# Early scratch tensors that share SBUF with the q/k tiles, and a ScalarE copy in the start-up sequence

A Trainium2 kernel in raw Bass, reviewed for correctness before it was run.

## The reference

~~~python
import math
import jax, jax.numpy as jnp
from jax import lax
import numpy as np
D_MODEL = 2048
BATCH = 1
SEQ = 256
DEPTH = 2
CHUNK = 64
HEAD_DIM = 64
ROPE_THETA = 10000.0
EPS = 1e-6
NEG_INF = -1e30
A_HEADS = 8
A_BACK = 8
REL_CLIP = 128
A_WIDTH = A_HEADS * HEAD_DIM
B_HEADS = 16
B_KV_HEADS = 2
B_GROUP = B_HEADS // B_KV_HEADS
WINDOW = 128
B_BACK = WINDOW // CHUNK - 1
B_WIDTH = B_HEADS * HEAD_DIM
B_KV_WIDTH = B_KV_HEADS * HEAD_DIM
C_HEADS = 4
C_DIM = HEAD_DIM
C_VDIM = 2 * HEAD_DIM
C_WIDTH = C_HEADS * C_VDIM
Q_BLOCK = 128
MIX_WIDTH = A_WIDTH + B_WIDTH + C_WIDTH
IN_COLS = [A_WIDTH, A_WIDTH, A_WIDTH, B_WIDTH, B_KV_WIDTH, B_KV_WIDTH, C_WIDTH, C_WIDTH, C_WIDTH]
IN_WIDTH = sum(IN_COLS)
D_FF = 4 * D_MODEL
kernel_name = "hybrid_chunk_streaming_encoder"
def rmsnorm(x, g):
    xf = x.astype(jnp.float32)
    y = xf * lax.rsqrt(jnp.mean(xf * xf, axis=-1, keepdims=True) + EPS)
    return (y * g.astype(jnp.float32)).astype(x.dtype)
def rope_tables(seq, dtype):
    inv_freq = 1.0 / (ROPE_THETA ** (jnp.arange(0, HEAD_DIM, 2, dtype=jnp.float32) / HEAD_DIM))
    ang = jnp.arange(seq, dtype=jnp.float32)[:, None] * inv_freq[None, :]
    ang = jnp.concatenate([ang, ang], axis=-1)
    return jnp.cos(ang).astype(dtype), jnp.sin(ang).astype(dtype)
def apply_rope(x, cos, sin):
    shape = (1, x.shape[1]) + (1,) * (x.ndim - 3) + (x.shape[-1],)
    c, s = cos.reshape(shape), sin.reshape(shape)
    half = x.shape[-1] // 2
    rot = jnp.concatenate([-x[..., half:], x[..., :half]], axis=-1)
    return x * c + rot * s
def chunk_band(t, n_back):
    b, s, h, d = t.shape
    nc = s // CHUNK
    tc = t.reshape(b, nc, CHUNK, h, d)
    pad = jnp.pad(tc, ((0, 0), (n_back, 0), (0, 0), (0, 0), (0, 0)))
    return jnp.concatenate([pad[:, j:j + nc] for j in range(n_back + 1)], axis=2)
def band_valid(nc, n_back):
    c = jnp.arange(nc)[:, None]
    j = jnp.arange(n_back + 1)[None, :]
    return jnp.repeat((c - n_back + j) >= 0, CHUNK, axis=1)
def mixer_chunked_relbias(q, k, v, q_g, k_g, rel_bias):
    b, s, h, d = q.shape
    nc = s // CHUNK
    q = rmsnorm(q, q_g)
    k = rmsnorm(k, k_g)
    qc = q.reshape(b, nc, CHUNK, h, d)
    kb = chunk_band(k, A_BACK)
    vb = chunk_band(v, A_BACK)
    scores = jnp.einsum('bnqhd,bnkhd->bnhqk', qc, kb).astype(jnp.float32) * (d ** -0.5)
    band_len = (A_BACK + 1) * CHUNK
    rel = (A_BACK * CHUNK + jnp.arange(CHUNK))[:, None] - jnp.arange(band_len)[None, :]
    idx = jnp.clip(rel, -REL_CLIP, REL_CLIP) + REL_CLIP
    scores = scores + rel_bias.astype(jnp.float32)[:, idx][None, None]
    valid = band_valid(nc, A_BACK)
    scores = jnp.where(valid[None, :, None, None, :], scores, NEG_INF)
    p = jax.nn.softmax(scores, axis=-1)
    out = jnp.einsum('bnhqk,bnkhd->bnqhd', p.astype(v.dtype), vb)
    return out.reshape(b, s, h * d)
def mixer_swa_sinks(q, k, v, q_g, k_g, sinks, cos, sin):
    b, s, h, d = q.shape
    nc = s // CHUNK
    q = apply_rope(rmsnorm(q, q_g), cos, sin)
    k = apply_rope(rmsnorm(k, k_g), cos, sin)
    qc = q.reshape(b, nc, CHUNK, B_KV_HEADS, B_GROUP, d)
    kb = chunk_band(k, B_BACK)
    vb = chunk_band(v, B_BACK)
    scores = jnp.einsum('bnqhgd,bnjhd->bnhgqj', qc, kb).astype(jnp.float32) * (d ** -0.5)
    valid = band_valid(nc, B_BACK)
    scores = jnp.where(valid[None, :, None, None, None, :], scores, NEG_INF)
    sink = jnp.broadcast_to(
        sinks.astype(jnp.float32).reshape(1, 1, B_KV_HEADS, B_GROUP, 1, 1),
        scores.shape[:-1] + (1,))
    p = jax.nn.softmax(jnp.concatenate([scores, sink], axis=-1), axis=-1)[..., :-1]
    out = jnp.einsum('bnhgqj,bnjhd->bnqhgd', p.astype(v.dtype), vb)
    return out.reshape(b, s, h * d)
def mixer_diff(q, k, v, q_g, k_g, lq1, lk1, lq2, lk2, subln_g, lam_init, cos, sin):
    b, s = q.shape[0], q.shape[1]
    q = apply_rope(rmsnorm(q, q_g), cos, sin)
    k = apply_rope(rmsnorm(k, k_g), cos, sin)
    lam = (jnp.exp(jnp.sum(lq1.astype(jnp.float32) * lk1.astype(jnp.float32)))
           - jnp.exp(jnp.sum(lq2.astype(jnp.float32) * lk2.astype(jnp.float32))) + lam_init)
    outs = []
    for i in range(s // Q_BLOCK):
        kend = (i + 1) * Q_BLOCK
        qi = q[:, i * Q_BLOCK:kend]
        ki = k[:, :kend]
        vi = v[:, :kend]
        scores = jnp.einsum('bqhpd,bkhpd->bhpqk', qi, ki).astype(jnp.float32) * (C_DIM ** -0.5)
        q_chunk = (i * Q_BLOCK + jnp.arange(Q_BLOCK)) // CHUNK
        k_chunk = jnp.arange(kend) // CHUNK
        allowed = k_chunk[None, :] <= q_chunk[:, None]
        scores = jnp.where(allowed[None, None, None], scores, NEG_INF)
        p = jax.nn.softmax(scores, axis=-1)
        diff = p[:, :, 0] - lam * p[:, :, 1]
        outs.append(jnp.einsum('bhqk,bkhd->bqhd', diff.astype(v.dtype), vi))
    out = jnp.concatenate(outs, axis=1)
    out = rmsnorm(out, subln_g) * (1.0 - lam_init)
    return out.reshape(b, s, C_WIDTH)
def setup_inputs(seed: int = 0) -> dict:
    key = jax.random.key(seed)
    ks = jax.random.split(key, 20)
    f32 = jnp.float32
    def nrm(k, shape, scale):
        return jax.random.normal(k, shape, f32) * scale
    def gain(k, shape):
        return 1.0 + 0.02 * jax.random.normal(k, shape, f32)
    L = DEPTH
    return {
        "x": jax.random.normal(ks[0], (BATCH, SEQ, D_MODEL), f32),
        "norm1_g": gain(ks[1], (L, D_MODEL)),
        "w_in": nrm(ks[2], (L, D_MODEL, IN_WIDTH), D_MODEL ** -0.5),
        "a_qnorm_g": gain(ks[3], (L, HEAD_DIM)),
        "a_knorm_g": gain(ks[4], (L, HEAD_DIM)),
        "a_rel_bias": nrm(ks[5], (L, A_HEADS, 2 * REL_CLIP + 1), 0.1),
        "b_qnorm_g": gain(ks[6], (L, HEAD_DIM)),
        "b_knorm_g": gain(ks[7], (L, HEAD_DIM)),
        "b_sinks": nrm(ks[8], (L, B_HEADS), 0.5),
        "c_qnorm_g": gain(ks[9], (L, C_DIM)),
        "c_knorm_g": gain(ks[10], (L, C_DIM)),
        "c_lambda_q1": nrm(ks[11], (L, C_DIM), 0.1),
        "c_lambda_k1": nrm(ks[12], (L, C_DIM), 0.1),
        "c_lambda_q2": nrm(ks[13], (L, C_DIM), 0.1),
        "c_lambda_k2": nrm(ks[14], (L, C_DIM), 0.1),
        "c_subln_g": gain(ks[15], (L, C_VDIM)),
        "w_out": nrm(ks[16], (L, MIX_WIDTH, D_MODEL), MIX_WIDTH ** -0.5),
        "norm2_g": gain(ks[17], (L, D_MODEL)),
        "w_up": nrm(ks[18], (L, D_MODEL, D_FF), D_MODEL ** -0.5),
        "w_down": nrm(ks[19], (L, D_FF, D_MODEL), D_FF ** -0.5),
    }
def reference(x, norm1_g, w_in, a_qnorm_g, a_knorm_g, a_rel_bias, b_qnorm_g, b_knorm_g, b_sinks,
              c_qnorm_g, c_knorm_g, c_lambda_q1, c_lambda_k1, c_lambda_q2, c_lambda_k2, c_subln_g,
              w_out, norm2_g, w_up, w_down):
    b, s, _ = x.shape
    cos, sin = rope_tables(s, x.dtype)
    splits = np.cumsum(IN_COLS)[:-1].tolist()
    for l in range(DEPTH):
        h = rmsnorm(x, norm1_g[l])
        proj = h @ w_in[l]
        aq, ak, av, bq, bk, bv, cq, ck, cv = jnp.split(proj, splits, axis=-1)
        out_a = mixer_chunked_relbias(
            aq.reshape(b, s, A_HEADS, HEAD_DIM), ak.reshape(b, s, A_HEADS, HEAD_DIM),
            av.reshape(b, s, A_HEADS, HEAD_DIM), a_qnorm_g[l], a_knorm_g[l], a_rel_bias[l])
        out_b = mixer_swa_sinks(
            bq.reshape(b, s, B_HEADS, HEAD_DIM), bk.reshape(b, s, B_KV_HEADS, HEAD_DIM),
            bv.reshape(b, s, B_KV_HEADS, HEAD_DIM), b_qnorm_g[l], b_knorm_g[l], b_sinks[l], cos, sin)
        lam_init = 0.8 - 0.6 * math.exp(-0.3 * l)
        out_c = mixer_diff(
            cq.reshape(b, s, C_HEADS, 2, C_DIM), ck.reshape(b, s, C_HEADS, 2, C_DIM),
            cv.reshape(b, s, C_HEADS, C_VDIM), c_qnorm_g[l], c_knorm_g[l],
            c_lambda_q1[l], c_lambda_k1[l], c_lambda_q2[l], c_lambda_k2[l], c_subln_g[l],
            lam_init, cos, sin)
        mixed = jnp.concatenate([out_a, out_b, out_c], axis=-1)
        x = x + mixed @ w_out[l]
        h2 = rmsnorm(x, norm2_g[l])
        x = x + jnp.square(jax.nn.relu(h2 @ w_up[l])) @ w_down[l]
    return x
_drawn_inputs = setup_inputs
def setup_inputs(seed=0):
    import zlib
    import numpy as np
    out = dict(_drawn_inputs(seed))
    spreads = {}
    factors = {'norm1_g': 3.223,
     'a_qnorm_g': 8.0,
     'a_knorm_g': 8.0,
     'a_rel_bias': 6.883,
     'b_qnorm_g': 8.0,
     'b_knorm_g': 8.0,
     'b_sinks': 8.0,
     'c_qnorm_g': 5.85,
     'c_knorm_g': 5.398,
     'c_lambda_q1': 4.092,
     'c_lambda_q2': 3.028,
     'c_lambda_k2': 2.67,
     'c_subln_g': 6.217}
    for name, (base, spread) in spreads.items():
        noise = np.random.default_rng([zlib.crc32(name.encode()), seed]).standard_normal(out[name].shape)
        drawn = base * np.exp(spread * noise) if base else spread * noise
        out[name] = __import__('jax').numpy.asarray(drawn.astype(out[name].dtype))
    for name, factor in factors.items():
        out[name] = (out[name] * factor).astype(out[name].dtype)
    return out
~~~

## The kernel before

This version passed the check below.

Parts that the change does not touch are left out, as marked.

~~~python
from contextlib import ExitStack
import concourse.bass as bass
import numpy as np
from concourse import mybir
F32 = mybir.dt.float32
F32R = mybir.dt.float32r
I32 = mybir.dt.int32
ALU = mybir.AluOpType
ACT = mybir.ActivationFunctionType
AX_X = mybir.AxisListType.X
P = 128
D = 2048
SEQ = 256
DEPTH = 2
CHUNK = 64
HD = 64
EPS = 1e-6
MASKED = -8e30
RT = SEQ // P
KT = D // P
IN_W = 4352
D_FF = 4 * D
CW = 512
REL = 128
RB = 2 * REL + 1
EXT = 384
PROJ = [("Cq", 2816, 512), ("Ck", 3328, 512), ("Cv", 3840, 512), ("Bkv", 2560, 256), ("Bq0", 1536, 512),
        ("Bq1", 2048, 512), ("Aq", 0, 512), ("Ak", 512, 512), ("Av", 1024, 512)]
NPROJ = len(PROJ)
UPC = 8
QK = [0, 1, 3, 4, 5, 6, 7]
ROPED = [0, 1, 3, 4, 5]
PU = NPROJ * UPC
PAIRS_CB, PAIRS_A = [6, 7, 2, 3, 4, 5], [0, 1]
OUT = ([(c, k) for c in (0, 1) for k in PAIRS_CB] + [(c, k) for k in PAIRS_A for c in (0, 1)]
       + [(c, k) for c in (2, 3) for k in PAIRS_CB + PAIRS_A])
OUT_LAST = {c: PU + max(i for i, u in enumerate(OUT) if u[0] == c) for c in range(4)}
UP0 = PU + len(OUT)
LOOP0 = UP0 + 32
LOOPS, LOOP_UNITS = 3, 64
DOWN3 = LOOP0 + LOOPS * LOOP_UNITS
UNITS = DOWN3 + 32
AHEAD = 4
RAWS = 8
FIRST_LOADS = 4
CHUNKS = NPROJ + 4 + 48
EVICTIONS = [(CHUNKS - 1) // 2, CHUNKS // 2]
LOOP_EVICTIONS = 6
SUMMED_UNITS = list(range(55, 83, 2))
VECTOR_SPLITS = UNITS - len(SUMMED_UNITS)
POOL_SCALES = {61: 6, 69: 7}
JOBS = 32
PAIRS = JOBS // 2
PAIR_AT = {**{25 + 4 * h: h for h in range(4)}, **{49 + 2 * n: 4 + n for n in range(8)}, **{71 + 2 * n: 12 + n for n in range(4)}}
EXPS = {s + 1: n for s, n in PAIR_AT.items()}
SCORES_AT = {s - (7 <= n <= 12 or n == 15): n for s, n in PAIR_AT.items()}
COMBINE = {s + 3: n for s, n in PAIR_AT.items() if n < 4}
WEIGHT = {s + (1 if n == 4 else 2): n for s, n in PAIR_AT.items() if n >= 4}
EXPS_FIRST = [s for s, n in EXPS.items() if n == 4]
FILLS = 28
PROBS_T = {**{s + 5: n for s, n in PAIR_AT.items() if n < 4},
           **{s + 3 + m: 2 * n - 4 + m for s, n in PAIR_AT.items() if n >= 4 for m in range(2)}}
VALUES = {s + (7 if n < 4 else 7 if n == 11 else 5): n for s, n in PAIR_AT.items()}
MIXES = len(VALUES)
POST_C = {46: 0, 50: 1}
T_USE = {**{n + 3: ("x1", 5 + n) for n in range(3)}, 14: ("qk", 0, 0), 15: ("qk", 0, 1), 23: ("qk", 1, 0), 24: ("qk", 1, 1),
         39: ("qk", 3, 0), 46: ("qk", 4, 0), 47: ("qk", 4, 1), 53: ("qk", 5, 0), 55: ("qk", 5, 1), 57: ("mixC", 6),
         59: ("qk", 6, 0), 61: ("qk", 6, 1), 65: ("mixC", 7), 67: ("qk", 7, 0), 69: ("qk", 7, 1)}
for _c in range(4):
    for _n in range(2):
        T_USE[OUT_LAST[_c] + 2 + 2 * _n + (3 if _c == 1 else 0)] = ("x2", 2 * _c + _n)
for _c in range(2):
    for _n in range(2):
        T_USE[DOWN3 + 16 + 4 * _c + 3 + 2 + 2 * _n] = ("x1", 2 * _c + _n)
T_USE[DOWN3 + 16 + 8 + 3 + 2] = ("x1", 4)
T_STEPS = sorted(T_USE)
T_NUMBER = {s: n for n, s in enumerate(T_STEPS)}
T_USES = len(T_STEPS)
T_BEFORE = 6
PANEL_STEPS = [s for s in T_STEPS if T_USE[s][0] != "qk"]
PANEL_NUMBER = {s: n for n, s in enumerate(PANEL_STEPS)}
PANELS = len(PANEL_STEPS)
PANELS_BEFORE = 5
PANEL_OF_MIX = {T_USE[s][1]: n for n, s in enumerate(PANEL_STEPS) if T_USE[s][0] == "mixC"}
FIRST_X2 = min(n for n, s in enumerate(PANEL_STEPS) if T_USE[s][0] == "x2")
NORM_AT = {11: (0, 1), 13: (0, 0), 20: (1, 1), 22: (1, 0), 38: (3, 0), 45: (4, 0), 46: (4, 1), 52: (5, 0), 54: (5, 1),
           58: (6, 0), 60: (6, 1), 66: (7, 0), 68: (7, 1)}
NORMS = list(NORM_AT.values())
ROPES = [(0, 0), (1, 0), (3, 0), (3, 1), (4, 0), (4, 1), (5, 0), (5, 1)]
STATS_AT = {8 * c + 7 + 1: c for c in QK}
STATS_EARLY = (56, 64)
EARLY_PANELS = [s for s in PANEL_STEPS if s < UPC]
FIRST_HI = {**{s: [s + 3] for s in range(6)}, 6: [9, 10], 7: [11]}
FIRST_SPLITS = {**{s: [s + 2] for s in range(6)}, 6: [8, 9], 7: [10, 11]}
EXPS_X1, EXPS_X2 = 0, {OUT_LAST[c] + 1: c for c in range(4)}
EXPS_X1_LATE = {DOWN3 + 16 + 4 * c + 4: c for c in range(3)}
G1, G1_NEXT, G2, A_GAIN, SUBLN, NLAM, SINK, NSINK, ONE, PARS = 0, 16, 32, 48, 49, 50, 51, 67, 83, 84
R_G1, R_G2, R_AQ, R_AK, R_SUB, ROWS = 0, 32, 64, 66, 68, 70
C_ID, C_MASK, C_MASKB, C_COS, C_SIN, CONSTS = 0, 128, 384, 640, 704, 768
def sliding(j):
    return 8 <= j < 24
def width(j):
    return 2 * P if sliding(j) else 3 * P
CONST_COS = P
CONST_SIN, CONST_MASK, CONST_MASKB = CONST_COS + 64, CONST_COS + 128, CONST_COS + 132
ON_CHIP = CONST_MASKB + 4
BIG = 3.0e38
def lam_init(layer):
    return 0.8 - 0.6 * float(np.exp(-0.3 * layer))
def vector_splits(n):
    return n - sum(u < n for u in SUMMED_UNITS)
def before(n, parity):
    return (n - 1) // 2 if parity == 0 else n // 2
def encoder(nc, x_in, norm1_g, w_in, a_qnorm_g, a_knorm_g, a_rel_bias, b_qnorm_g, b_knorm_g, b_sinks, c_qnorm_g,
            c_knorm_g, c_lambda_q1, c_lambda_k1, c_lambda_q2, c_lambda_k2, c_subln_g, w_out, norm2_g, w_up, w_down,
            consts, out):
    with ExitStack() as ctx:
        def sb(name, shape, dt=F32):
            return ctx.enter_context(nc.sbuf_tensor(name, shape, dt))
        def sem(name):
            return ctx.enter_context(nc.semaphore(name))
        x = sb("x", [P, RT, D])
        xt_both = sb("xt", [P, KT, 2, SEQ], F32R)
        xt = [xt_both[:, :, h, :] for h in range(2)]
        ht = [sb(f"ht_{h}", [P, KT, SEQ], F32R) for h in ("hi", "lo")]
        raw_ring = sb("raw_ring", [P, RAWS, 2, CW])
        w_hi = sb("w_hi", [P, AHEAD, 2, CW], F32R)
        w_lo = sb("w_lo", [P, AHEAD, 2, CW], F32R)
        head_in = sb("head_in", [P, RT * CW])
        head_sq = sb("head_sq", [P, RT * CW])
        mlp_t = [head_in, head_sq]
        qk_t = [sb(f"qk_t{i}", [P, 4, SEQ]) for i in range(3)]
        kb_t = sb("kb_t", [P, 2, SEQ])
        v_ca = sb("v_ca", [P, RT, CW])
        v_b = sb("v_b", [P, RT, P])
        v_mid = sb("v_mid", [P, P])
        probs = sb("probs", [P, 4, 3 * P])
        probs_t = sb("probs_t", [P, 3, 3 * P])
        rows = probs_t[0:ROWS, 0, 0:P]
        junk = probs_t[:, :, :].rearrange("p s n -> p (s n)")[:, P:P + CW]
        mixed = sb("mixed", [P, RT, CW])
        panel = sb("panel", [P, 2, 2, SEQ])
        bias_t = sb("bias_t", [P, 8, SEQ])
        const = sb("const", [P, ON_CHIP])
        gains = sb("gains", [P, DEPTH, 4, HD])
        rope_c = sb("rope_c", [P, 4, RT, HD])
        rope_s = sb("rope_s", [P, 4, RT, HD])
        par = sb("par", [P, DEPTH, PARS])
        cur = sb("cur", [P, PARS])
        x_sums = sb("x_sums", [P, 2, RT, 4])
        lam = sb("lam", [P, 2 * DEPTH])
        neg_max = sb("neg_max", [P, JOBS, RT])
        sums = sb("sums", [P, JOBS, RT])
        sink_e = sb("sink_e", [P, 16, RT])
        small = sb("small", [P, 9, 16])
        minus_half = small[:, 1, :]
        rel_rows = kb_t[0:DEPTH * 8, :, :].rearrange("p g q -> p (g q)")
        lam_in = mixed[:, 0, :]
        rstd = sb("rstd", [P, 2, RT])
        psum = ctx.enter_context(nc.psum_tensor("psum", [P, 8, CW], F32))
        ps_t, acc = psum[:, 1, :], psum[:, 2:6, :]
        ps_s, ps_p, ps_v = [psum[:, 6, 0:3 * P], psum[:, 0, 0:3 * P]], psum[:, 7, :], ps_t
        ps_rows = psum[:, 0, :]
        ext_dram = nc.dram_tensor("ext_bias", (DEPTH, 8, EXT), F32, kind="Internal").ap()
        ident = const[:, 0:P]
        start_banks = [acc[:, n, :] for n in range(4)] + [ps_t[:, :]]
        def banks(n):
            return [acc[:, 2 * (n % 2) + r, :] for r in range(RT)] if n else [psum[:, 6, :], psum[:, 7, :]]
        def up_banks(n):
            return psum[:, 4 * (n % 2):4 * (n % 2) + 4, :]
        raw_loaded = [sem(f"raw_loaded{i}") for i in range(RAWS)]
        hi_ready = sem("hi_ready")
        split_done = sem("split_done")
        lo_negated = sem("lo_negated")
        lo_summed = [sem(f"lo_summed{i}") for i in range(2)]
        unit_done = sem("unit_done")
        evicted = [sem("evicted0"), sem("evicted1")]
        first_out = sem("first_out")
        summed = sem("summed")
        roped = sem("roped")
        rope_ready = sem("rope_ready")
        normed = sem("normed")
        t_ready = sem("t_ready")
        t_free = sem("t_free")
        scored = sem("scored")
        maxed = sem("maxed")
        exped = sem("exped")
        combined = sem("combined")
        pt_ready = sem("pt_ready")
        pt_copied = sem("pt_copied")
        pv_ready = sem("pv_ready")
        pv_copied = sem("pv_copied")
        pair_hi = sem("pair_hi")
        weighted = sem("weighted")
        mix_ready = sem("mix_ready")
        panel_hi = sem("panel_hi")
        panel_done = sem("panel_done")
        x_squared = sem("x_squared")
        rstd_ready = sem("rstd_ready")
        row_total = sem("row_total")
        c_summed = sem("c_summed")
        head_rstd = sem("head_rstd")
        c_rstd = sem("c_rstd")
        lo_out = sem("lo_out")
        relu2 = sem("relu2")
        h_hi = sem("h_hi")
        h_done = sem("h_done")
        bias_loaded = sem("bias_loaded")
        x_loaded = [sem(f"x_loaded{k}") for k in range(8)]
        ident_loaded, g1_loaded, const_loaded, rows_loaded, misc_loaded, rel_loaded, lam_loaded = (
            sem(f"{n}_loaded") for n in ("ident", "g1", "const", "rows", "misc", "rel", "lam"))
        cos_loaded, gains_loaded = sem("cos_loaded"), sem("gains_loaded")
        rows_t = sem("rows_t")
        lam_dot, lam_exp = sem("lam_dot"), sem("lam_exp")
        ext_ready, ext_stored = sem("ext_ready"), sem("ext_stored")
        cur_ready = sem("cur_ready")
        dve_chain, pool_chain = sem("dve_chain"), sem("pool_chain")
        zeroed = sem("zeroed")
        mid_loaded = sem("mid_loaded")
        stored = sem("stored")
        row0_done, row0_out = sem("row0_done"), sem("row0_out")
        H_CHUNKS = 16
        class Place:
            def __init__(self, l, i=None):
                self.l, self.i = l, i
            def at(self, per_layer, n, per_turn=0):
                v = self.l * per_layer + n
                return v if self.i is None else v + self.i * per_turn
            def unit(self, u):
                return self.at(UNITS, u, LOOP_UNITS)
            def evictions(self, chunk):
                p = chunk % 2
                return self.at(EVICTIONS[p], before(chunk, p) + 1, LOOP_EVICTIONS)
        def lo_sum_of(pl, u):
            n = SUMMED_UNITS.index(u)
            return lo_summed[n % 2], 16 * pl.at(len(SUMMED_UNITS) // 2, n // 2 + 1)
        def mlp_steps(first, kinds):
            s, n = first, {UP0: 13, LOOP0: 17, DOWN3: 17 + 36}[first]
            for kind in kinds:
                if kind == "up":
                    for q in range(4):
                        for k in range(UPC):
                            yield s, "up", q // 2, q, k, n
                            s += 1
                        n += 1
                else:
                    for c in range(8):
                        for k in range(4):
                            yield s, "down", c // 4, c, k, n
                            s += 1
                        n += 1
        def layer_steps(eng, l, do_mix, do_mlp):
            pl = Place(l)
            for s in range(UP0):
                do_mix(pl, s)
            for st in mlp_steps(UP0, ["up"]):
                do_mlp(pl, *st)
            for i in range(LOOPS):
                for st in mlp_steps(LOOP0, ["down", "up"]):
                    do_mlp(Place(l, i), *st)
            for st in mlp_steps(DOWN3, ["down"]):
                do_mlp(pl, *st)
        def proj_or_out(s):
            if s < PU:
                return s // UPC, s % UPC, PROJ[s // UPC][2]
            c, k = OUT[s - PU]
            return NPROJ + c, k, CW
        def bcast(ap, shape):
            return ap.to_broadcast(shape)
        def late_chunk(s, part, c, k, lag):
            if part == "up":
                if k == lag and c > 0:
# ... lines 273 to 279 left out
        def load_x(eng, k):
            cols = slice(k * 2 * P, (k + 1) * 2 * P)
            eng.dma_start(x[:, :, cols], x_in[0, :, cols].rearrange("(r p) n -> p r n", p=P)).then_inc(x_loaded[k], 16)
        block = ctx.enter_context(nc.Block())
        @block.sync
        def _(sp):
# ... lines 286 to 573 left out
        def _(act):
            def split_hi(pl, u, cols=CW):
                act.wait_ge(raw_loaded[u % RAWS], pl.at(16 * UNITS // RAWS, 16 * (u // RAWS + 1), 16 * LOOP_UNITS // RAWS))
                act.wait_ge(unit_done, pl.unit(u + 1))
                act.copy(w_hi[:, u % AHEAD, :, 0:cols], raw_ring[:, u % RAWS, :, 0:cols]).then_inc(hi_ready, 1)
                if u in SUMMED_UNITS:
                    act.activation(w_lo[:, u % AHEAD, :, :], raw_ring[:, u % RAWS, :, :], ACT.Copy, scale=-1.0).then_inc(lo_negated, 1)
            def hi_of_panel(pl, s, n=None):
                if n is None:
                    n, use, wait = pl.at(PANELS, PANELS_BEFORE + PANEL_NUMBER[s]), T_USE[s], None
                    slot = PANEL_NUMBER[s] % 2
                    act.wait_ge(t_free, pl.at(T_USES, T_BEFORE + T_NUMBER[s] + 1))
                    k = use[1]
                    dst = xt[0] if use[0] in ("x1", "x2") else ht[0]
                else:
                    slot, k, dst = n % 2, n, xt[0]
                    act.wait_ge(t_free, n + 2)
                act.copy(dst[:, 2 * k:2 * k + 2, :], panel[:, slot, :, :]).then_inc(panel_hi, 1)
            def square_x(pl, which, c, count, waits):
                for s, v in waits:
                    act.wait_ge(s, v)
                for r in range(RT):
                    if count is not None or r:
                        act.wait_ge(x_squared, r if count is None else count + r)
                    act.activation(junk, x[:, r, c * CW:(c + 1) * CW], ACT.Square,
                                   accum_out=x_sums[:, which, r, c:c + 1]).then_inc(x_squared, 1)
            def evict_proj(pl, c):
                name, _, cols = PROJ[c]
                p, bank = c % 2, banks(c)
                act.wait_ge(unit_done, pl.unit(8 * c + 8 + AHEAD))
                if c == 0:
                    act.wait_ge(rstd_ready, pl.at(2, 1))
                for r in range(RT):
                    scale = rstd[:, 0, r:r + 1]
                    if name == "Bkv":
                        act.activation(head_sq[:, r * P:(r + 1) * P], bank[r][:, 0:P], ACT.Square, scale=scale)
                        act.activation(head_in[:, r * P:(r + 1) * P], bank[r][:, 0:P], ACT.Copy, scale=scale)
                        dst, src = v_b[:, r, :], bank[r][:, P:2 * P]
                    else:
                        dst = v_ca[:, r, :] if name in ("Cv", "Av") else head_in[:, r * CW:(r + 1) * CW]
                        src = bank[r]
                        if name not in ("Cv", "Av"):
                            act.activation(head_sq[:, r * CW:(r + 1) * CW], src, ACT.Square, scale=scale)
                    last = act.activation(dst, src, ACT.Copy, scale=scale)
                last.then_inc(evicted[p] if c else first_out, 1)
            def copy_qk(pl, s):
                _, c, r = T_USE[s]
                act.wait_ge(t_ready, pl.at(T_USES, T_BEFORE + T_NUMBER[s] + 1))
                if c == 3:
                    act.wait_ge(ext_stored, 16)
                    act.copy(kb_t[:, :, :], ps_t[:, :]).then_inc(t_free, 1)
                    return
                dst = qk_t[{0: 0, 1: 1, 4: 2, 5: 1, 6: 0, 7: 1}[c]][:, :, r * P:(r + 1) * P]
                src = ps_t[:, :].rearrange("p (b q) -> p b q", b=4)
                if c == 7:
                    act.activation(dst, src, ACT.Copy, scale=cur[:, A_GAIN:A_GAIN + 1]).then_inc(t_free, 1)
                else:
                    act.copy(dst, src).then_inc(t_free, 1)
            def exponentials(pl, j):
                act.wait_ge(maxed, pl.at(JOBS, j + 2))
                s = probs[:, j % 4, :]
                act.activation(s[:, 0:P], s[:, 0:P], ACT.Exp, bias=neg_max[:, j, 0:1], scale=-1.0,
                               accum_out=sums[:, j, 0:1])
                rest = slice(P, width(j))
                last = act.activation(s[:, rest], s[:, rest], ACT.Exp, bias=neg_max[:, j, 1:2], scale=-1.0,
                                      accum_out=sums[:, j, 1:2])
                if 8 <= j < 24:
                    h = j - 8
                    last = act.activation(sink_e[:, h, :], neg_max[:, j, :], ACT.Exp, bias=cur[:, SINK + h:SINK + h + 1])
                last.then_inc(exped, 1)
            def copy_values(pl, n):
                act.wait_ge(pv_ready, pl.at(MIXES, n + 1))
                if n < 4:
                    act.copy(mixed[:, :, n * P:(n + 1) * P], ps_v[:, 0:2 * P].rearrange("p (r d) -> p r d", r=RT)).then_inc(pv_copied, 1)
                else:
                    act.copy(ht[0][:, n % 12, :], ps_v[:, 0:SEQ]).then_inc(pair_hi, 1)
            def mix(pl, s):
                u = s + AHEAD
                if pl.l == 0 and s == 18:
                    tables()
                if s - 1 in PANEL_NUMBER and s - 1 not in EARLY_PANELS:
                    hi_of_panel(pl, s - 1)
                if s in EARLY_PANELS:
                    hi_of_panel(pl, s)
                if pl.l == 0 and s < 3:
                    hi_of_panel(pl, None, 2 + s)
                if s in EXPS_FIRST:
                    for m in range(2):
                        exponentials(pl, 2 * EXPS[s] + m)
                if pl.l == 0 and s in FIRST_HI:
                    for v in FIRST_HI[s]:
                        split_hi(pl, v)
                else:
                    split_hi(pl, u, PROJ[u // UPC][2] if u < PU else CW)
                if pl.l == 0 and s < 4:
                    square_x(pl, 0, s, 2 * s if s else None, [(x_loaded[2 * s], 16), (x_loaded[2 * s + 1], 16)])
                if pl.l and s == EXPS_X1:
                    square_x(pl, 0, 3, pl.at(16, 6), [(evicted[0], pl.at(EVICTIONS[0], 1))])
                if s in EXPS_X2:
                    c = EXPS_X2[s]
                    square_x(pl, 1, c, pl.at(16, 8 + 2 * c), [(evicted[(NPROJ + c) % 2], pl.evictions(NPROJ + c) + 1)])
                evicts = s < PU and s % UPC == UPC - 1
                if evicts:
                    if s in VALUES:
                        copy_values(pl, VALUES[s])
                    if s in T_USE and T_USE[s][0] == "qk":
                        copy_qk(pl, s)
                    evict_proj(pl, s // UPC)
                if s in VALUES and not evicts:
                    copy_values(pl, VALUES[s])
                if s in T_USE and T_USE[s][0] == "qk" and not evicts:
                    copy_qk(pl, s)
                if s in EXPS and s not in EXPS_FIRST:
                    for m in range(2):
                        exponentials(pl, 2 * EXPS[s] + m)
            def activations(pl, s, part, c, k, n):
                if part == "up" and k == UPC - 1:
                    act.wait_ge(unit_done, pl.unit(s + 1 + AHEAD))
                    act.copy(mlp_t[c % 2][:, :].rearrange("p (f q) -> p f q", f=4), up_banks(n)[:, :, SEQ:2 * SEQ]).then_inc(lo_out, 1)
                late = late_chunk(s, part, c, k, 1)
                if late is not None:
                    q, count = late
                    act.wait_ge(relu2, pl.at(H_CHUNKS, count + 1, 4))
                    act.copy(ht[0][:, 4 * q:4 * q + 4, :].rearrange("p k n -> p (k n)"), mlp_t[q % 2][:, :]).then_inc(h_hi, 1)
            def mlp(pl, s, part, buf, c, k, n):
                if s - 1 in PANEL_NUMBER and used(pl, s - 1):
                    hi_of_panel(pl, s - 1)
                if pl.l < DEPTH - 1 or s + AHEAD < UNITS:
                    split_hi(pl, s + AHEAD)
                activations(pl, s, part, c, k, n)
                if s in EXPS_X2:
                    cc = EXPS_X2[s]
                    square_x(pl, 1, cc, pl.at(16, 8 + 2 * cc), [(evicted[(NPROJ + cc) % 2], pl.evictions(NPROJ + cc) + 1)])
                if s in EXPS_X1_LATE and used(pl, s):
                    cc = EXPS_X1_LATE[s]
                    m = CHUNKS - 4 + cc
                    square_x(pl, 0, cc, pl.at(16, 16 + 2 * cc), [(evicted[m % 2], pl.evictions(m) + 1)])
            def tables():
                act.wait_ge(ext_ready, 1)
                act.dma_start(ext_dram.rearrange("l h n -> (l h) n"), rel_rows[:, 0:EXT]).then_inc(ext_stored, 16)
                act.wait_ge(lam_dot, 1)
                act.activation(lam[:, :], lam[:, :], ACT.Exp).then_inc(lam_exp, 1)
            act.dma_start(const[:, 0:P], consts[:, C_ID:C_ID + P]).then_inc(ident_loaded, 16)
            act.sem_inc(pv_copied, 1)
            start = Place(0)
            for n in range(2):
                hi_of_panel(start, None, n)
                split_hi(start, n)
            split_hi(start, 2)
            for l in range(DEPTH):
                layer_steps(act, l, mix, mlp)
        @block.vector
        def _(dve):
            links = [0]
            def link(ins):
                links[0] += 1
                ins.then_inc(dve_chain, 1)
                dve.wait_ge(dve_chain, links[0])
            def split_lo(pl, u, cols=CW):
                dve.wait_ge(hi_ready, pl.unit(u + 1))
                dve.tensor_tensor(w_lo[:, u % AHEAD, :, 0:cols], raw_ring[:, u % RAWS, :, 0:cols],
                                  w_hi[:, u % AHEAD, :, 0:cols].bitcast(F32), ALU.subtract).then_inc(split_done, 1)
            def panel_v(pl, s, n=None):
                if n is None:
                    use, slot, bank = T_USE[s], PANEL_NUMBER[s] % 2, ps_t[:, :]
                    dve.wait_ge(t_ready, pl.at(T_USES, T_BEFORE + T_NUMBER[s] + 1))
                    if s == PANEL_STEPS[0] and pl.l:
                        dve.wait_ge(cur_ready, pl.l + 1)
                    kind, k, g = use[0], use[1], par[:, 0, :] if pl.l == 0 and s in EARLY_PANELS else cur
                    col = {"x1": G1 if s < PU else G1_NEXT, "x2": G2}.get(kind)
                    if col is not None:
                        gain = g[:, col + 2 * k:col + 2 * k + 2]
                    else:
                        gain = bcast(g[:, SUBLN:SUBLN + 1], [P, 2])
                    dve.wait_ge(panel_done, pl.at(PANELS, PANELS_BEFORE + PANEL_NUMBER[s] - (s != PANEL_STEPS[0])))
                else:
                    slot = n % 2
                    dve.wait_ge(t_ready, n + 2)
                    bank = start_banks[n]
                    gain = par[:, 0, G1 + 2 * n:G1 + 2 * n + 2]
                    if n >= 2:
                        dve.wait_ge(panel_done, n - 1)
                dve.tensor_tensor(panel[:, slot, :, :], bank.rearrange("p (k q) -> p k q", k=2),
                                  gain.unsqueeze(2).to_broadcast([P, 2, SEQ]), ALU.mult).then_inc(t_free, 1)
            def panel_lo(pl, s, n=None):
                if n is None:
                    use, slot = T_USE[s], PANEL_NUMBER[s] % 2
                    dve.wait_ge(panel_hi, pl.at(PANELS, PANELS_BEFORE + PANEL_NUMBER[s] + 1))
                    hi, lo = xt if use[0] in ("x1", "x2") else ht
                    k = use[1]
                else:
                    slot, k, (hi, lo) = n % 2, n, xt
                    dve.wait_ge(panel_hi, n + 1)
                dve.tensor_tensor(lo[:, 2 * k:2 * k + 2, :], panel[:, slot, :, :], hi[:, 2 * k:2 * k + 2, :].bitcast(F32),
                                  ALU.subtract).then_inc(panel_done, 1)
            def row_norm(pl, which):
                dve.wait_ge(x_squared, pl.at(16, 8 if which == 0 else 16))
                tot = small[:, 4, 0:RT]
                total = dve.tensor_reduce(tot, x_sums[:, which, :, :], AX_X, ALU.add)
                if which == 0:
                    total.then_inc(row_total, 1)
                else:
                    link(total)
                    link(dve.tensor_scalar(tot, tot, 1.0 / D, EPS, ALU.mult, ALU.add))
                    dve.reciprocal(rstd[:, 1, :], tot).then_inc(rstd_ready, 1)
            def head_sums(pl, c):
                n = 4 if c == 3 else 16
                if c:
                    dve.wait_ge(evicted[c % 2], pl.evictions(c) + 1)
                else:
                    dve.wait_ge(first_out, pl.l + 1)
                dve.tensor_reduce(small[:, 5, 0:n], head_sq[:, 0:n * HD].rearrange("p (g d) -> p g d", d=HD), AX_X,
                                  ALU.add).then_inc(summed, 1)
            def rope(pl, c):
                t, heads, half, r = c, 8, HD // 2, 1
                lo, hi = slice(0, half), slice(half, HD)
                a_r, b_r = (v[:, r * CW:(r + 1) * CW].rearrange("p (h d) -> p h d", h=heads) for v in (head_in, head_sq))
                def table(of, first, m):
                    return of[:, t, r, first:first + m].unsqueeze(1).to_broadcast([P, heads, m])
                dve.wait_ge(rope_ready, pl.l + 1)
                dve.wait_ge(summed, pl.at(len(QK), QK.index(c) + 1))
                dve.tensor_tensor(b_r[:, :, lo], a_r[:, :, hi], table(rope_s, 0, half), ALU.mult)
                link(dve.tensor_tensor(b_r[:, :, hi], a_r[:, :, lo], table(rope_s, half, half), ALU.mult))
                link(dve.tensor_tensor(a_r, a_r, table(rope_c, 0, HD), ALU.mult))
                dve.tensor_tensor(a_r[:, :, lo], a_r[:, :, lo], b_r[:, :, lo], ALU.subtract)
                link(dve.tensor_tensor(a_r[:, :, hi], a_r[:, :, hi], b_r[:, :, hi], ALU.add))
            def head_norm(pl, c, r):
                dve.wait_ge(head_rstd, pl.at(len(QK), QK.index(c) + 1))
                if c in ROPED and (c, r) in ROPES:
                    dve.wait_ge(roped, pl.at(len(ROPES), ROPES.index((c, 1 if c == 3 else r)) + 1))
                if c == 3:
                    for r in range(RT):
                        src = head_in[:, r * P:(r + 1) * P].rearrange("p (g d) -> p g d", g=2).unsqueeze(2).to_broadcast([P, 2, 2, HD])
                        f = small[:, 8, 2 * r:2 * r + 2].unsqueeze(2).unsqueeze(3).to_broadcast([P, 2, 2, HD])
                        dst = head_sq[:, r * SEQ:(r + 1) * SEQ].rearrange("p (g t d) -> p g t d", g=2, t=2)
                        last = dve.tensor_tensor(dst, src, f, ALU.mult)
                    last.then_inc(normed, 1)
                else:
                    v = head_in[:, r * CW:(r + 1) * CW].rearrange("p (g d) -> p g d", d=HD)
                    f = small[:, 8, 8 * r:8 * r + 8].unsqueeze(2).to_broadcast([P, 8, HD])
                    dve.tensor_tensor(v, v, f, ALU.mult).then_inc(normed, 1)
            def mask_and_max(pl, j):
                dve.wait_ge(scored, pl.at(JOBS, j + 1))
                if j == 24:
                    dve.wait_ge(bias_loaded, pl.at(32, 32))
                for r, (lo, n) in enumerate(((0, P), (P, width(j) - P))):
                    if j < 24:
                        col = CONST_MASK + (0 if sliding(j) and r else (SEQ - n) // CHUNK)
                        add = const[:, col:col + n // CHUNK].unsqueeze(2).to_broadcast([P, n // CHUNK, CHUNK])
                    else:
                        add = bass.AP(bias_t[:, :, :].tensor, (j - 24) * SEQ + n - 1, [[8 * SEQ, P], [-CHUNK, n // CHUNK], [-1, CHUNK]])
                    to, of = (v.rearrange("p (c d) -> p c d", d=CHUNK) for v in (probs[:, j % 4, lo:lo + n], ps_s[j % 2][:, lo:lo + n]))
                    first = BIG if not 8 <= j < 24 else cur[:, NSINK + j - 8:NSINK + j - 7]
                    last = dve.tensor_tensor_reduce(to, of, add, -0.125, first,
                                                    ALU.add, ALU.min, neg_max[:, j, r:r + 1])
                last.then_inc(maxed, 1)
            def combine(pl, h):
                j = 2 * h
                dve.wait_ge(exped, pl.at(JOBS, j + 2))
                f = small[:, 6, 0:4].rearrange("p (m r) -> p m r", m=2)
                link(dve.reciprocal(f, sums[:, j:j + 2, :]))
                link(dve.tensor_scalar(small[:, 6, 2:4], small[:, 6, 2:4], cur[:, NLAM:NLAM + 1], None, ALU.mult))
                a, b = probs[:, j % 4, :], probs[:, (j + 1) % 4, :]
                parts = ((0, P), (P, 3 * P))
                dve.tensor_scalar(b[:, 0:P], b[:, 0:P], small[:, 6, 2:3], None, ALU.mult)
                link(dve.tensor_scalar(b[:, P:3 * P], b[:, P:3 * P], small[:, 6, 3:4], None, ALU.mult))
                for r, (lo, hi) in enumerate(parts):
                    last = dve.scalar_tensor_tensor(a[:, lo:hi], a[:, lo:hi], small[:, 6, r:r + 1], b[:, lo:hi], ALU.mult, ALU.add)
                last.then_inc(combined, 1)
            def copy_probs(pl, f):
                dve.wait_ge(pt_ready, pl.at(FILLS, f + 1))
                cols = slice(0, width(2 * f if f < 4 else f + 4))
                dve.tensor_copy(probs_t[:, f % 3, cols], ps_p[:, cols]).then_inc(pt_copied, 1)
            def post_c(pl, part):
                if part == 0:
                    dve.wait_ge(pv_copied, pl.at(MIXES, 5))
                    for r in range(RT):
                        for h in range(4):
                            v = mixed[:, r, h * P:(h + 1) * P]
                            last = dve.tensor_tensor_reduce(
                                panel[:, :, :, :].rearrange("p s k q -> p (s k q)")[:, (4 * r + h) * P:(4 * r + h + 1) * P], v, v, 1.0, 0.0,
                                ALU.mult, ALU.add, small[:, 6, r * 4 + h:r * 4 + h + 1])
                    last.then_inc(c_summed, 1)
                else:
                    dve.wait_ge(c_rstd, pl.l + 1)
# ... lines 859 to 1128 left out
_INS = ["x", "norm1_g", "w_in", "a_qnorm_g", "a_knorm_g", "a_rel_bias", "b_qnorm_g", "b_knorm_g", "b_sinks", "c_qnorm_g",
# ... lines 1130 to 1145 left out
def kernel(**inputs):
    import concourse.bacc as _bacc
    from concourse.bass_utils import run_bass_kernel_spmd as _run
    nc = _bacc.Bacc("TRN2", target_bir_lowering=False, num_devices=1)
    arrays, args = {}, []
    for name in _INS + ["consts"]:
        a = np.ascontiguousarray(_constants() if name == "consts" else inputs[name])
        arrays[f"in_{name}_dram"] = a
        args.append(nc.dram_tensor(f"in_{name}_dram", a.shape, mybir.dt.from_np(a.dtype), kind="ExternalInput").ap())
    args.append(nc.dram_tensor("out_0_dram", (1, SEQ, D), F32, kind="ExternalOutput").ap())
# ... lines 1156 to 1159 left out
~~~

## The change

The change reserves two float32r scratch tensors, `t_hi` and `t_lo`, for the start of the kernel and releases them at once, so that the `qk_t` tiles declared next take the same SBUF bytes. The q/k tiles are not needed until the first projection has been evicted, so the scratch costs no extra space in a nearly full SBUF. ScalarE fills the first third of `t_hi` with the first 512 columns of `x` before its ordinary start-up work, as a first use of the shared region.

~~~diff
--- before.py
+++ after.py
@@ -128,8 +128,11 @@
         w_lo = sb("w_lo", [P, AHEAD, 2, CW], F32R)
         head_in = sb("head_in", [P, RT * CW])
         head_sq = sb("head_sq", [P, RT * CW])
         mlp_t = [head_in, head_sq]
+        with ExitStack() as early:
+            t_hi = early.enter_context(nc.sbuf_tensor("t_hi", [P, 3, CW], F32R))
+            t_lo = early.enter_context(nc.sbuf_tensor("t_lo", [P, 3, CW], F32R))
         qk_t = [sb(f"qk_t{i}", [P, 4, SEQ]) for i in range(3)]
         kb_t = sb("kb_t", [P, 2, SEQ])
         v_ca = sb("v_ca", [P, RT, CW])
         v_b = sb("v_b", [P, RT, P])
@@ -714,8 +717,9 @@
                 act.wait_ge(lam_dot, 1)
                 act.activation(lam[:, :], lam[:, :], ACT.Exp).then_inc(lam_exp, 1)
             act.dma_start(const[:, 0:P], consts[:, C_ID:C_ID + P]).then_inc(ident_loaded, 16)
             act.sem_inc(pv_copied, 1)
+            act.copy(t_hi[:, 0, :], x[:, 0, 0:CW])
             start = Place(0)
             for n in range(2):
                 hi_of_panel(start, None, n)
                 split_hi(start, n)
~~~

## The check

The check is the build for the chip, then a run in the instruction-level simulator with its race detector on. The run must end, and the outputs must be finite and agree with the reference within bounds. The ways it can end:

A. it passes
B. a data race: two accesses to the same memory (SBUF, PSUM or DRAM) that nothing orders, a PSUM bank conflict among them
C. a semaphore race: a wait that different increments can meet, or an increment or clear that is not ordered with a wait and can change what the wait sees
D. deadlock or hang: instructions wait on each other for ever, whether the build finds the cycle, the simulator stops, or the run times out
E. NaN or inf turns up in an output or on the way
F. wrong values: finite, but they differ from the reference by more than the check allows
G. a read of memory that was never written or still holds another tile's data, or an access out of bounds
H. the build refuses the kernel: no space, an operand or instruction that the hardware rules do not allow, or a check of the builder such as low-precision accumulation
I. the chip stops the program with an error

## The review, before the run

**Space.** `t_hi` and `t_lo` each take 3 × 512 × 4 = 6 KiB per partition, 12 KiB together. The three `qk_t` tiles also take 3 × 4 KiB = 12 KiB. The tensors before them add up to about 152 KiB: `x` 16, `xt` 32, `ht` 32, `raw_ring` 32, `w_hi` and `w_lo` 32, and the two head buffers 8. All tensors declared in the listing come to about 207 KiB, against roughly 208 usable. The change fits only because `early` closes before `qk_t` is allocated. Peak use is then unchanged.

**Use of `t_hi` after its context closed.** `act.copy(t_hi[:, 0, :], ...)` is emitted long after the `with ExitStack() as early:` block has ended. A builder that tracks live handles could refuse it. Nothing shown says that it does. The handle should still carry its address.

**Destination bytes.** `t_hi[:, 0, :]` is 2 KiB at the start of `qk_t[0]`, that is `qk_t[0][:, 0:2, :]`. Its next writer is `copy_qk` for chunk 0 at steps 14 and 15, also on ScalarE, behind a `t_ready` wait. PE reads the tile only after those copies increment `t_free`. Many waits of ScalarE lie between, among them waits on `t_free` that follow a later ScalarE copy through VectorE's wait on `panel_hi`. No reader of `qk_t[0]` sees the scratch value, and nothing reads `t_hi` or `t_lo` at all. This side looks safe.

**Source bytes.** This place deserves the least trust. The copy reads `x[:, 0, 0:CW]`, which is row tile 0, columns 0 to 511. `load_x` writes 256 columns per DMA: `cols = slice(k * 2 * P, (k + 1) * 2 * P)`, with `.then_inc(x_loaded[k], 16)`. The copy therefore reads what `load_x(0)` and `load_x(1)` write, and it needs both `x_loaded[0] >= 16` and `x_loaded[1] >= 16`.

Before the copy, ScalarE's program holds only `act.dma_start(const[:, 0:P], ...)` and `act.sem_inc(pv_copied, 1)`. Neither is a wait. The first ScalarE wait comes later, inside `hi_of_panel(start, None, 0)`: `act.wait_ge(t_free, n + 2)`. The existing reader of the same columns shows how to ensure this. `square_x(pl, 0, s, ..., [(x_loaded[2 * s], 16), (x_loaded[2 * s + 1], 16)])` waits on both semaphores.

Nothing orders the opposite direction either. The copy carries no `then_inc`, and no line shown makes a loading queue wait until the read is over. The read and the two DMA writes are unordered both ways. The result being unused does not matter to a race detector, because the overlap of addresses is enough.

**Timing.** The copy can issue almost at once. The Trainium skill's page on DMA bandwidth and descriptors puts a transfer's fixed cost at about 2 µs. The copy therefore most likely reads `x` while the load is in flight. If the loads are not issued by then, those bytes would still be NaN in the simulator, so an uninitialised read or a NaN check is the rival outcome. The load queue's code is among the lines left out. If its DMAs are recorded at issue, the race is reported when the copy starts.

**Semaphore counts.** The copy increments nothing and waits for nothing. `hi_ready`, `panel_hi`, `t_free` and the rest keep their values, so no deadlock and no semaphore race is added.

**Dtypes and shapes.** Source and destination are both [128, 512]. A float32 to float32r copy on ScalarE is already used for `w_hi`. This is safe.

**Numerics.** No output depends on the copied values, so wrong values are unlikely. PSUM is not touched.

Chances: A 3%, B 61%, C 1%, D 1%, E 11%, F 1%, G 12%, H 9%, I 1%.

Forecast: B

## The result

The version failed with a data race.

~~~text
RaceCondition: Single-core race (core 0)
READ(x) without proper synchronization with prior op WRITE(x) that updates x_loaded0 to 16, but this READ only waited on x_loaded0 >= 0. The prior op is SDMA packets on HWDGE queue of SP (qSPDynamicHW) engines 0,1,2,3,4,5,6,7,8,9,10,11,12,13,14,15 (#1 on engine 0).
Prior Instruction I-53 :  SP DMACopy out=[dt.float32@x_set:[[4096, 128], [2048, 2], [1, 256]]] in=[dt.float32@in_x_dram_set:[[2048, 128], [262144, 2], [1, 256]]] queue=qSPDynamicHW mode=Copy oob_is_err=True cce_op=AluOpType.bypass single_packet=False ant_dge_precooked=True  update:S[x_loaded0]+=16
Current Instruction I-14120 : ACT TensorCopy out=[dt.float32r@t_hi_set:[[1536, 128], [1, 512]]] in=[dt.float32@x_set:[[4096, 128], [1, 512]]] 
~~~

## Why

The fault is the one line `act.copy(t_hi[:, 0, :], x[:, 0, 0:CW])` at the head of ScalarE's program. It reads columns 0 to 511 of row tile 0 of `x` without waiting for the loads that write them.

In `load_x`, each load of `x` covers 256 columns of both row tiles: `cols = slice(k * 2 * P, (k + 1) * 2 * P)`, ending in `.then_inc(x_loaded[k], 16)`. The 512 columns that the copy reads are therefore written by the loads with k = 0 and k = 1. Each reports on its own semaphore, `x_loaded[0]` and `x_loaded[1]`.

ScalarE's program up to the copy is `act.dma_start(const[:, 0:P], ...)`, `act.sem_inc(pv_copied, 1)` and then the copy. None of these waits. The first wait, on `t_free`, is in `hi_of_panel(start, None, n)` after it. The first ScalarE wait on `x_loaded` is later still, in `square_x`.

The tool's message matches this arithmetic. The earlier write is the SP DMA with pattern `[[4096, 128], [2048, 2], [1, 256]]`: 128 partitions, two row tiles 2048 elements apart, and 256 columns. The read is `[[4096, 128], [1, 512]]`. With the load's start at column 0, which its semaphore `x_loaded0` gives, the two overlap in the first 256 columns of row tile 0. The write reports done when `x_loaded0` reaches 16. The reader "only waited on x_loaded0 >= 0", which means that it had not waited at all.

The message names only the first load. By the code the second load has the same gap on `x_loaded[1]`, so a repair must cover both.

No repair is shown. One that keeps the copy in place puts two waits in front of it (not run):

~~~python
act.wait_ge(x_loaded[0], 16)
act.wait_ge(x_loaded[1], 16)
act.copy(t_hi[:, 0, :], x[:, 0, 0:CW])
~~~

By the code this should cure the reported race, because the read then starts after both loads have landed. `square_x` takes the same two waits for the same columns. Since nothing reads `t_hi`, deleting the copy would remove the race as well (not run); the version before had no such copy and passed.

The `with ExitStack() as early:` block has nothing to do with this report. The race is on `x`, the source. The report itself shows the copy with `t_hi_set` as its output, so the build accepted a handle whose context had closed.

Some things stay open. The run stopped at this report, so it does not show whether the bytes of `x` had landed when the copy read them. It does not show how the checker would treat the later writes of `qk_t`, which by declaration order should take the bytes of `t_hi` and `t_lo`. SP's program is left out, so it is not proved that the two waits cannot stall the start. No line shown makes the loads of `x` depend on ScalarE.

## On a chip

The race is real on a chip: the Trainium skill's page on DMA bandwidth and descriptors says that only the full count of 16 means that all data has landed, so the copy could read old bytes of `x`. By the code it would probably not change the outputs here, since nothing reads `t_hi`, and `copy_qk` writes `qk_t[0]`, which should lie over it, before its values are used. No chip run is shown.

## The review in hindsight

The review was right in both cause and letter. The deciding step was to list what ScalarE does before the copy and find that "Neither is a wait". It then set this against `square_x`, which waits on `x_loaded[0]` and `x_loaded[1]` for the same columns.

It also worked out that 512 columns span two loads of 256. This gives the gap on the second semaphore, which the tool did not get as far as naming.

It closed the destination separately and did not let the unused result excuse the read: "The result being unused does not matter to a race detector". Its remark that the copy most likely reads `x` while the load is in flight is neither confirmed nor refuted by the message. It gave an uninitialised read or NaN as the rival outcome, and the race was reported first. No real flaw shows.

## What to carry to other kernels

When an instruction is added at the head of an engine's program, list every wait that this engine has passed by then. A tensor loaded by DMA is safe to read only after the semaphore of each load that overlaps the read has reached its full count, and something the reading engine waits for must ensure this. Work out from the slice widths how many loads that is, and compare with the waits of an existing reader of the same columns. An unordered read whose result nobody uses is still a race.
